# A change to a kernel

A Trainium2 kernel in raw Bass. Each change is traced through the code before it is run; then its result is given, and at the end why.

## The inputs

From the reference program:

~~~python
D_MODEL = 1024
BATCH = 1
SEQ = 256
DEPTH = 2
GRID_W = 64
CTX_LEN = 256
RET_HEADS = 4
RET_DK = 128
RET_DV = 256
RET_CHUNK = 128
RET_GAMMA_EXP0 = 5
NA_HEADS = 8
NA_DH = 64
NA_KH_MAX = 8
NA_KW = 16
FOU_GROUPS = 4
FOU_DG = 128
N_BRANCH = 3
D_FF = 2816
ROPE_BASE = 10000.0
LN_EPS = 1e-6
RET_QK_W = RET_HEADS * RET_DK
RET_V_W = RET_HEADS * RET_DV
NA_W = NA_HEADS * NA_DH
FOU_W = FOU_GROUPS * FOU_DG
SPLIT_SIZES = (RET_QK_W, RET_QK_W, RET_V_W, RET_V_W, NA_W, NA_W, NA_W, FOU_W, N_BRANCH * D_MODEL)
SPLIT_POINTS = tuple(sum(SPLIT_SIZES[:i + 1]) for i in range(len(SPLIT_SIZES) - 1))
D_IN = sum(SPLIT_SIZES)
DEEPNORM_ALPHA = (2 * DEPTH) ** 0.25
DEEPNORM_BETA = (8 * DEPTH) ** -0.25
kernel_name = 'hybrid_retention_natten_fnet_prefix_trunk'
~~~

The reference program's inputs, by name, type and shape:

~~~text
x: float32 [1, 256, 1024]
c: float32 [1, 1024]
ctx: float32 [1, 256, 1024]
c_ctx: float32 [1024]
ada_w: float32 [2, 1024, 9216]
ada_b: float32 [2, 9216]
ln_w: float32 [2, 3, 1024]
ln_b: float32 [2, 3, 1024]
ffa_w1: float32 [2, 1024, 2816]
ffa_w3: float32 [2, 1024, 2816]
ffa_w2: float32 [2, 2816, 1024]
mix_w_in: float32 [2, 1024, 8192]
ret_decay_logit: float32 [2, 2, 4]
ret_gn_w: float32 [2, 1024]
ret_gn_b: float32 [2, 1024]
ret_w_out: float32 [2, 1024, 1024]
na_rpb: float32 [2, 8, 15, 31]
na_w_out: float32 [2, 512, 1024]
fou_w_out: float32 [2, 512, 1024]
mix_w_o: float32 [2, 1024, 1024]
ffb_w1: float32 [2, 1024, 2816]
ffb_w3: float32 [2, 1024, 2816]
ffb_w2: float32 [2, 2816, 1024]
~~~

## The kernel

This version passes the check below. Parts that the changes do not touch are left out, as marked.

~~~python
import itertools
from contextlib import ExitStack
import concourse.bass as bass
from concourse import mybir
F32 = mybir.dt.float32
F32R = mybir.dt.float32r
ALU = mybir.AluOpType
ACT = mybir.ActivationFunctionType
AXX = mybir.AxisListType.X
P = 128
D = 1024
KD = D // P
SEQ = CTX = 256
TOK = SEQ + CTX
NT = TOK // P
LT = SEQ // P
DEPTH = 2
FF = 2816
KF = FF // P
# ... lines 20 to 26 left out
EPS = 1e-6
# ... lines 28 to 30 left out
RING = 4
TAIL = RING
# ... lines 33 to 77 left out
def trunk(nc, io, out):
# ... lines 79 to 81 left out
    with ctx:
        def sem(name):
            return ctx.enter_context(nc.semaphore(name))
        def sb(name, shape, dt=F32, scope=ctx):
            return scope.enter_context(nc.sbuf_tensor(name, shape, dt))
        ps = ctx.enter_context(nc.psum_tensor("ps", [P, 8, 512], F32))
        adaT = sb("adaT", [P, DEPTH, 72])
        modT = sb("modT", [P, 2, 2, KD, 2])
# ... lines 90 to 101 left out
        st = sb("st", [P, 2, 2, 12])
        mv = sb("mv", [P, 2, NT, 4])
        vmean = sb("vmean", [P, 2, RH])
        rvs = sb("rvs", [P, 36, LT])
        rve, nhalf = rvs[:, 0:4], rvs[:, 4]
# ... lines 107 to 109 left out
        x = sb("x_res", [P, NT, D])
        raw = sb("raw", [P, RING, UN])
        wh = sb("wh", [P, RING, UN], F32R)
        wl = sb("wl", [P, RING, UN], F32R)
# ... lines 114 to 121 left out
        with Scope() as s:
            lnw, lnb = sb("lnw", [P, D], scope=s), sb("lnb", [P, D], scope=s)
            tA, tB = sb("tA", [P, 2, D], scope=s), sb("tB", [P, 2, D], scope=s)
            adarow = tA[0:72, 1, 0:2 * P].rearrange("p (l c) -> p l c", l=DEPTH)
            pad = tA[0:NH * RPB_R, 0, 0:DEPTH * TAB].rearrange("p (l c) -> p l c", l=DEPTH)
        with Scope() as s:
            rv = sb("rv", [P, NT, RH * DV], scope=s)
# ... lines 129 to 132 left out
        with Scope() as s:
            nkq = sb("nkq", [P, 2, 4, TOK], scope=s)
            nv = sb("nv", [P, NT, NH * DH], scope=s)
# ... lines 136 to 143 left out
        with Scope() as mix:
# ... lines 145 to 160 left out
            with Scope() as s:
                bias = sb("bias", [P, 2, LT, SEQ], scope=s)
# ... lines 163 to 165 left out
            with Scope() as s:
                ol = sb("ol", [P, KD, TOK], F32R, scope=s)
        tab = nc.dram_tensor("rpb_table", [DEPTH, NH, RPB_R, TAB], F32).ap()
        loaded = [sem(f"loaded{i}") for i in range(RING)]
        w_rounded, w_split, unit_done = sem("w_rounded"), sem("w_split"), sem("unit_done")
        c_in, ident_in, const_in, pad_zero, pad_in, tab_in, dist_in, dft_in, adab_in = [
            sem(n) for n in ("c_in", "ident_in", "const_in", "pad_zero", "pad_in", "tab_in", "dist_in", "dft_in", "adab_in")]
        x_in, tables_set, c_sig, c_silu = [sem(n) for n in ("x_in", "tables_set", "c_sig", "c_silu")]
        lg_abs, lg_exp, lg_ready = sem("lg_abs"), sem("lg_exp"), sem("lg_ready")
        ada_loaded = [sem(f"ada_loaded{i}") for i in range(AR)]
# ... lines 176 to 183 stand in the diff
        rg_sig, rg_silu = sem("rg_sig"), sem("rg_silu")
        rope_mm, rope_done = sem("rope_mm"), sem("rope_done")
        dec_arg, dec_exp, dec_ready = sem("dec_arg"), sem("dec_exp"), sem("dec_ready")
        rv_tile, nv_tile, r_score, r_prob, r_out, r_sq, r_raw, r_var, r_vare, r_rstd, r_spread, r_taken, r_fin = [
            sem(n) for n in ("rv_tile", "nv_tile", "r_score", "r_prob", "r_out", "r_sq", "r_raw", "r_var", "r_vare", "r_rstd", "r_spread", "r_taken", "r_fin")]
        f_one, f_onec, f_two, f_hi, f_lo = [sem(n) for n in ("f_one", "f_onec", "f_two", "f_hi", "f_lo")]
        bias_in = [sem(f"bias_in{i}") for i in range(2)]
        bias_masked = sem("bias_masked")
        n_score, n_max, n_exp, n_jd, n_turn, n_turnc, n_out, n_hi, n_lo = [
# ... lines 193 to 199 stand in the diff
        def htiles(i):
            return NT if i < SUBS - 1 else LT
        def post0(i):
            return sum(tiles(j) for j in range(i))
        def pre0(i):
            return sum(htiles(j) for j in range(i))
        def both(i):
            return tiles(i) == NT
        def y_tiles(i):
            return i
        OUT_BANKS = ((6, 0, 2, 4), (6, 0, 2, 4), (2, 4, 6, 0), (6, 0, 2, 4), (6, 0), (2, 4))
        def h_bank(i, t):
            return OUT_BANKS[i - 1][t] if i else (2, 4, 6, 0)[t]
        def in_banks(i):
            return [h_bank(i, t) + j for t in range(LT) for j in range(2)]
# ... lines 215 to 239 left out
        def streams(i):
            return 2 if tiles(i) == NT else 1
# ... lines 242 to 253 left out
        def chunk_streams(s, w):
            return streams(s) if w == 2 else htiles(s) // LT
# ... lines 256 to 260 left out
        def load_bias(queue, l, h):
            for r in range(ROWS):
# ... lines 263 to 265 left out
                queue.dma_start(bias[part:part + GRID_W, h % 2, r // 2, :].rearrange("p (r c) -> p r c", r=ROWS), src)\
# ... lines 267 to 269 left out
        def _(sp):
            def unit(u, src):
                if u >= N_FIRST + RING:
                    sp.wait_ge(w_split, u - RING + 1)
                elif u >= RING:
                    sp.wait_ge(unit_done, u - RING + 1)
                s = u % RING
# ... lines 277 to 290 left out
            def rows(w, c0, n, k0=0, k1=KD):
                return w[k0 * P:k1 * P, bass.ds(c0, n)].rearrange("(k p) n -> p k n", p=P)
# ... lines 293 to 297 left out
            def ln_params(i):
# ... lines 299 to 301 left out
                elif i >= 1:
# ... lines 303 to 305 left out
            def ffn(i):
# ... lines 307 to 323 left out
                for q in range(KF * (2 if both(i) else 1)):
                    k0 = q % KF
                    unit(u + q, w2[k0 * P:(k0 + 1) * P, :].rearrange("(k p) n -> p k n", p=P))
# ... lines 327 to 375 left out
                sp.dma_start(out[0, t * P:(t + 1) * P, :], x[:, t, :]).then_inc(stored, 16)
            sp.wait_ge(stored, 16 * LT)
        @block.scalar
        def _(act):
            A = nc.scalar
            def rounded(u):
                if u >= END:
                    return
                s = u % RING
# ... lines 385 to 396 stand in the diff
                b = h_bank(i, t)
                y = ps[:, b:b + 2].rearrange("p a n -> p (a n)").rearrange("p (k n) -> p k n", k=KD)
                s = t // LT
                for k in range(KD):
# ... lines 401 to 407 stand in the diff
                sh_ = (stage_m if i % 3 == 1 else stage_f)[0]
                half, k0 = divmod(q, n)
                if q >= TAIL:
                    act.wait_ge(unit_done, u + q - TAIL + 1)
                if i % 3 == 1:
                    act.wait_ge(g_sum, 5 + 40 * (i // 3) + 5 * (k0 + 1))
                else:
                    act.wait_ge(ff_mul, 2 + ff0(i) + half_step(i, k0, half) + 1)
                A.activation(sh_[:, q % TAIL], src[:, k0, half * SEQ:(half + 1) * SEQ], ACT.Copy).then_inc(stage_hi, 1)
            def down(i, u, src, n):
                for q in range(TAIL, n * (2 if both(i) else 1)):
# ... lines 419 to 470 stand in the diff
                f, b = 2 * l * RH + h, (2 * l + 1) * RH + h
                act.wait_ge(dec_arg, RH * l + h + 1)
                if RH * l + h >= 1:
                    act.wait_ge(dec_ready, RH * l + h)
                A.activation(dec[:, h % 2, 0:2], dec[:, h % 2, 0:2], ACT.Exp)
                A.activation(dec2[:], dist[:, 2], ACT.Exp, scale=small[:, 5, f:f + 1])
                A.activation(dec[:, h % 2, 2:4], dist[:, 3], ACT.Exp, scale=small[:, 5, b:b + 1]).then_inc(dec_exp, 1)
            def retention(l):
                items, b = r_items[l], r0[l]
# ... lines 480 to 482 left out
                for t, (h, s) in enumerate(items):
# ... lines 484 to 489 left out
                    A.activation(rq2[:, t % 2], y, ACT.Square).then_inc(r_sq, 1)
                    A.copy(kq[:, h::4, s * SEQ:(s + 1) * SEQ], y).then_inc(r_raw, 1)
            def attention(l, N):
                items, b = n_items[l], n0[l]
                per = len(items) // NH
                for t in range(len(items) + 4):
                    if t < len(items):
# ... lines 497 to 500 left out
                        A.activation(prob[:, t % 3, 0:n], ps[:, SCORE_BANKS[t % 3], 0:n], ACT.Exp, bias=nmax[:, t % 3, 1:2],
                                     accum_out=nmax[:, t % 3, 2:3]).then_inc(n_exp, 1)
                    if 2 <= t < len(items) + 2:
# ... lines 504 to 507 left out
                            act.wait_ge(n_out, b + v - 1)
                        A.copy(probT[:, v % 2, 0:n], ps[:, 2 + v % 2, 0:n]).then_inc(n_turnc, 1)
                    if 0 <= t - (len(items) - RING) < RING:
                        rounded(AT["merge", l] + t - (len(items) - RING))
                    if t >= 4 and (t - 3) % (2 * per) == 0:
                        pr = (t - 3) // (2 * per) - 1
                        act.wait_ge(n_out, b + 2 * per * (pr + 1))
                        A.copy(ah[:, pr, 0:N], ps[:, 4 + pr % 2, 0:N]).then_inc(n_hi, 1)
            def mixer(l):
                i, N = 3 * l + 1, mid(l)
# ... lines 518 to 531 stand in the diff
                act.dma_start(dft_n[:], io["k_dft_n"]).then_inc(dft_in, 16)
                for p in range(4):
                    act.wait_ge(in_copied, 4 + in0[l] + max(n for n, (r, a, b) in enumerate(ret_steps(l)) if r // 2 == p) + 1)
                    if p >= 2:
                        act.wait_ge(rg_silu, 4 * l + p - 1)
                    A.activation(rp[:, p % 2].rearrange("p a n -> p (a n)").rearrange("p (a n) -> p a n", a=2)[:, :, 0:N],
                                 rgz[:, 2 * p:2 * p + 2, 0:N], ACT.Sigmoid).then_inc(rg_sig, 1)
                act.wait_ge(lg_ready, 1)
                decay(l, 0)
                u = AT["rv", l]
                for k in range(KD):
                    rounded(u + 4 + k)
                retention(l)
                u = AT["fu", l]
                for j in range(4):
                    rounded(u + 4 + j)
                for t, (gr, s) in enumerate(f_items[l]):
                    act.wait_ge(f_two, f0[l] + t + 1)
                    A.copy(fh[:, gr, s * SEQ:(s + 1) * SEQ], ps[:, 6 + t % 2, 0:SEQ]).then_inc(f_hi, 1)
# ... lines 551 to 554 left out
                for j in range(8):
                    rounded(u + 4 + j)
                u = AT["nv", l]
                for t in range(NT):
                    act.wait_ge(*((nv_tile, (NT - 1) * l + t + 1) if t < NT - 1 else (unit_done, u + 4)))
                    A.copy(nv[:, t], ps[:, t]).then_inc(nv_copied, 1)
                attention(l, N)
                for p in range(2):
                    A.copy(oh[:, 4 * p:4 * p + 4, 0:N], rgz[:, 4 * p:4 * p + 4, 0:N]).then_inc(o_hi, 1)
                u = AT["merge", l]
                def gate(v, mm, w):
                    act.wait_ge(unit_done, v + 2 * w + 1)
                    act.wait_ge(g_sum, 40 * l + 5 * mm + 2 * w + 1)
                    A.activation(sg[:, w, 0:N], ps[:, (0, 2, 5)[w], 0:N], ACT.Sigmoid).then_inc(g_sig, 1)
                for mm in range(KD):
                    v = u + 5 * mm
                    rounded(v + 4)
                    gate(v, mm, 0)
                    rounded(v + 5)
                    rounded(v + 6)
                    gate(v, mm, 1)
                    rounded(v + 7)
                    rounded(v + 8)
# ... lines 578 to 589 left out
            A.activation(c2s, c2[:], ACT.Sigmoid).then_inc(c_sig, 1)
# ... lines 591 to 608 left out
            A.activation(small[:, 0], lgt[:], ACT.Abs).then_inc(lg_abs, 1)
            act.wait_ge(lg_abs, 1)
            A.activation(small[:, 1], small[:, 0], ACT.Exp, scale=-1.0).then_inc(lg_exp, 1)
            for l in range(DEPTH):
                ffn(3 * l)
                begin(3 * l + 1, AT["ret_in", l])
                mixer(l)
                begin(3 * l + 2, AT["w13", 3 * l + 2])
                ffn(3 * l + 2)
                if 3 * l + 3 < SUBS:
                    begin(3 * l + 3, AT["w13", 3 * l + 3])
# ... lines 620 to 640 stand in the diff
                        if post and t < tiles(i - 1):
                            pool.wait_ge(post_stat, post0(i - 1) + t + 1)
                            rstd(0, t, post_rstd)
                    for t in range(LT * s, LT * s + LT):
                        if pre and t < htiles(i):
                            pool.wait_ge(pre_stat, pre0(i) + t + 1)
                            rstd(1, t, pre_rstd)
            G.memset(pad, 0.0).then_inc(pad_zero, 1)
            G.memset(mean256[:], 1.0 / DV)
            G.memset(nhalf, -0.5).then_inc(tables_set, 1)
            norm(0, False, True)
            for l in range(DEPTH):
                norm(3 * l + 1, True, True)
                for t in range(len(r_items[l])):
                    pool.wait_ge(r_vare, r0[l] + t + 1)
                    G.tensor_tensor(rve[:, t % 4], rve[:, t % 4], nhalf, ALU.pow).then_inc(r_rstd, 1)
                for h in range(NH):
                    pool.wait_ge(bias_in[h % 2], 16 * ROWS * (l * NH // 2 + h // 2 + 1))
                    b = bias[:, h % 2].rearrange("p q (r c) -> p (q r) c", c=GRID_W)
                    G.tensor_tensor(b, b, wmask[:].unsqueeze(1).broadcast_to([P, LT * ROWS, GRID_W]), ALU.add)\
                     .then_inc(bias_masked, 1)
                norm(3 * l + 2, True, True)
                norm(3 * l + 3, True, 3 * l + 3 < SUBS)
        @block.vector
        def _(dve):
            V = nc.vector
            steps = [0]
            def link(ins):
                steps[0] += 1
                ins.then_inc(dve_step, 1)
                dve.wait_ge(dve_step, steps[0])
            def f(ap):
                return ap.bitcast(F32)
            def split(u):
# ... lines 675 to 677 left out
                s = u % RING
                V.tensor_tensor(wl[:, s, :], raw[:, s, :], f(wh[:, s, :]), ALU.subtract).then_inc(w_split, 1)
            def ada(i, n):
# ... lines 681 to 683 left out
                for st in range(chunk_streams(s, w)):
                    c = c2[:, st, kt:kt + 1]
                    if kt == 0:
                        if m:
                            dve.wait_ge(ada_mm, ada_sums(i) + (0, gate_halves(i + 1) - gate_halves(i), gate_halves(i + 1) - gate_halves(i) + 1)[n // KD])
                        ins = V.tensor_scalar(acc[:, st], araw[:, m % AR], c, None, ALU.mult)
                    else:
                        dve.wait_ge(ada_step, ada_ops[m - 1] + st + 1)
                        ins = V.scalar_tensor_tensor(out=acc[:, st], in0=araw[:, m % AR], scalar=c, in1=acc[:, st], op0=ALU.mult, op1=ALU.add)
                    ins.then_inc(ada_step, 1)
            def take_gates(i, st, banks):
                dve.wait_ge(gbias_in, 16 * (i + 1))
                for h in range(2):
                    dve.wait_ge(ada_mm, ada_sums(i) + 2 * st + h + 1)
                    w = slice(h * 512, (h + 1) * 512)
                    V.scalar_tensor_tensor(out=gateB[:, st, w], in0=ps[:, banks[h], :], scalar=float(DV), in1=gbias[:, w], op0=ALU.mult,
                                           op1=ALU.add).then_inc(gate_ready, 1)
            def take_mods(s, w, bank, scale):
                ns = htiles(s) // LT
# ... lines 703 to 705 left out
                V.scalar_tensor_tensor(out=modT[:, s % 2, w, :, 0:ns], in0=y[:, :, 0:ns], scalar=scale, in1=b, op0=ALU.mult,
                                       op1=ALU.add).then_inc(mods_ready, 1)
            def turned_mods(i, w):
                t = i + 1
                ns = htiles(t) // LT
                c = t % 3 * 3 * KD + w * KD
                dve.wait_ge(ada_mm, ada_sums(i + 1) - 1 + w)
                for st in range(ns):
                    b0 = free_bank(i, st)
                    y = ps[:, b0:b0 + 2].rearrange("p a n -> p (a n)").rearrange("p (k n) -> p k n", k=KD)
                    ins = V.tensor_reduce(modT[:, t % 2, w, :, st], y, AXX, ALU.add)
                link(ins)
                m = modT[:, t % 2, w, :, 0:ns]
                b = adaT[:, t // 3, c:c + KD].unsqueeze(2).broadcast_to([P, KD, ns])
                V.tensor_tensor(m, m, b, ALU.add).then_inc(mods_ready, 1)
            def next_mods(i, w, bank):
                dve.wait_ge(ada_mm, ada_sums(i + 1) - 1 + w)
                take_mods(i + 1, w, bank, float(DV))
            def stats(src, which, t, done):
# ... lines 725 to 731 stand in the diff
                dve.wait_ge(ln_in, 32 * i)
                if t == (LT if both(k) else 0):
                    dve.wait_ge(y_tile, y_tiles(k) + 1)
                else:
                    dve.wait_ge(unit_done, u + n * (1 + t // LT))
                dve.wait_ge(gate_ready, gate_halves(i))
                link(V.scalar_tensor_tensor(out=a, in0=ps[:, b:b + 2].rearrange("p a n -> p (a n)"),
                                            scalar=1.0 if k % 3 == 1 else 0.5, in1=gateB[:, t // LT], op0=ALU.mult, op1=ALU.mult))
                link(V.scalar_tensor_tensor(out=a, in0=x[:, t], scalar=ALPHA, in1=a, op0=ALU.mult, op1=ALU.add))
                stats(a, 0, t, post_stat)
            def front(i, t):
                a = tA[:, t % 2]
                dve.wait_ge(post_rstd, post0(i - 1) + t + 1)
                link(V.scalar_tensor_tensor(out=a, in0=a, scalar=mv[:, 0, t, 0:1], in1=lnw[:], op0=ALU.subtract, op1=ALU.mult))
                V.scalar_tensor_tensor(out=x[:, t], in0=a, scalar=mv[:, 0, t, 2:3], in1=lnb[:], op0=ALU.mult,
                                       op1=ALU.add).then_inc(x_ready, 1)
                if i < SUBS and t < htiles(i):
                    dve.wait_ge(x_ready, post0(i - 1) + t + 1)
                    stats(x[:, t], 1, t, pre_stat)
            def rest(i, t):
                dve.wait_ge(h_hi, pre0(i) + t + 1)
                V.tensor_tensor(hl[:, :, t * P:(t + 1) * P], tB[:, t % 2].rearrange("p (k n) -> p k n", k=KD),
                                f(hh[:, :, t * P:(t + 1) * P]), ALU.subtract).then_inc(h_lo, 1)
            def first_norm():
                ada(-1, 0)
                dve.wait_ge(x_in, 16 * NT)
                for t in range(NT):
# ... lines 759 to 764 stand in the diff
                dve.wait_ge(adab_copied, 1)
                for l in range(DEPTH):
                    b = adaT[:, l].rearrange("p (s w k) -> p s w k", w=3, k=KD)[:, :, 1, :]
                    ins = V.tensor_scalar(b, b, 1.0, None, ALU.add)
                link(ins)
                dve.wait_ge(unit_done, N_FIRST)
                take_mods(0, 1, 7, 1.0)
                dve.wait_ge(ada_mm, 1)
# ... lines 773 to 786 stand in the diff
                residual(i, 0)
                residual(i, 1)
# ... lines 789 to 796 stand in the diff
                sh_, sl_ = stage_m if i % 3 == 1 else stage_f
                half, k0 = divmod(q, n)
                dve.wait_ge(stage_hi, stage0(i) + q + 1)
                V.tensor_tensor(sl_[:, q % TAIL], src[:, k0, half * SEQ:(half + 1) * SEQ], f(sh_[:, q % TAIL]),
                                ALU.subtract).then_inc(stage_lo, 1)
            def down(i, u, src, n):
                for q in range(TAIL, n * (2 if both(i) else 1)):
                    split(u + q)
                    stage(i, src, n, q)
                    if both(i):
                        k0 = q - n
                        if k0 == 4:
                            residual(i + 1, 0)
                        if k0 == (6 if n == KF else 5):
                            residual(i + 1, 1)
# ... lines 812 to 818 stand in the diff
                            rest(i + 1, 1)
            def ffn(i):
                u, m = AT["w13", i], ff0(i)
                B, steps = in_banks(i), ffn_steps(i)
                n_ada, n = KD * len(chunks(i)), 0
                pace, gate_step = (FFN_ADA, 12) if i + 1 < SUBS else (LAST_ADA, 9)
                for q, (p, lo, hi) in enumerate(steps):
# ... lines 826 to 831 stand in the diff
                        if q == 0:
# ... lines 833 to 845 stand in the diff
                    dve.wait_ge(ff_gate, m + q + 1)
                    dve.wait_ge(unit_done, v + 2)
                    V.tensor_tensor(g[:, p, lo:hi], sgb, ps[:, B[2 * j + 1], lo:hi], ALU.mult).then_inc(ff_mul, 1)
                    if q == gate_step:
                        for st in range(streams(i)):
                            b0 = free_bank(i, st)
                            take_gates(i, st, (b0, b0 + 1))
                    if i + 1 < SUBS and q in (17, 22):
                        turned_mods(i, (q - 17) // 5)
# ... lines 855 to 859 left out
            def rope(l, j, k, bank):
                t = kq[:, k, 0:SEQ]
                dve.wait_ge(rope_mm, 8 * l + j + 1)
                V.tensor_tensor(rq2[:, j % 2, 0], ps[:, bank, 0:SEQ], ropeS[:], ALU.mult)
                link(V.tensor_tensor(t, t, ropeC[:], ALU.mult))
                V.tensor_tensor(t, t, rq2[:, j % 2, 0], ALU.add).then_inc(rope_done, 1)
            def dec_first(l, h):
                ff_, bb = 2 * l * RH + h, (2 * l + 1) * RH + h
                d = dec[:, h % 2, 0:2]
                link(V.tensor_scalar(d, dist[:, 0], small[:, 5, ff_:ff_ + 1], None, ALU.mult))
                V.scalar_tensor_tensor(out=d, in0=dist[:, 1], scalar=small[:, 5, bb:bb + 1], in1=d, op0=ALU.mult,
                                       op1=ALU.add).then_inc(dec_arg, 1)
# ... lines 872 to 875 left out
            def retention(l):
                items, b = r_items[l], r0[l]
                per = len(items) // RH
                def probs(t):
                    h, s = items[t]
                    if t % per == 0:
                        dve.wait_ge(dec_exp, RH * l + h + 1)
                        V.tensor_tensor(dec[:, h % 2, 2:4], dec[:, h % 2, 2:4], dec2[:], ALU.add).then_inc(dec_ready, 1)
# ... lines 884 to 889 left out
                    V.scalar_tensor_tensor(out=rp[:, t % 2, 0:n], in0=y, scalar=float(DK ** -0.5), in1=dec[:, h % 2, 0:n],
                                           op0=ALU.mult, op1=ALU.mult).then_inc(r_prob, 1)
                def variance(t):
                    dve.wait_ge(r_var, b + t + 1)
                    V.tensor_scalar(rve[:, t % 4], ps[:, 6, 0:LT], EPS, None, ALU.add).then_inc(r_vare, 1)
                def finish(t):
# ... lines 896 to 899 left out
                    for a in range(2):
                        k = 2 * h + a
                        ins = V.scalar_tensor_tensor(out=kq[:, 4 * a + h, w], in0=ps[:, 7, 0:SEQ], scalar=gnw[:, l, k:k + 1],
                                                     in1=kq[:, 4 * a + h, w], op0=ALU.mult, op1=ALU.mult)
                    ins.then_inc(r_taken, 1)
                    dve.wait_ge(r_taken, b + t + 1)
                    for a in range(2):
                        k = 2 * h + a
                        ins = V.scalar_tensor_tensor(out=rgz[:, k, w], in0=kq[:, 4 * a + h, w], scalar=gnb[:, l, k:k + 1],
                                                     in1=rgz[:, k, w], op0=ALU.add, op1=ALU.mult)
# ... lines 910 to 922 left out
            def attention(l, N):
                items, b = n_items[l], n0[l]
                per = len(items) // NH
                def invert(t):
# ... lines 927 to 929 left out
                    link(V.reciprocal(nmax[:, t % 3, 3:4], nmax[:, t % 3, 2:3]))
                    V.tensor_scalar(jd[:, t % 3], flip[:] if items[t][1] == 0 else ident[:], nmax[:, t % 3, 3:4], None,
                                    ALU.mult).then_inc(n_jd, 1)
                def maximum(t):
# ... lines 934 to 936 left out
                    if s == 0:
                        if q == 0:
                            dve.wait_ge(bias_masked, NH * l + h + 1)
                        link(V.tensor_tensor(y[:, 0:SEQ], y[:, 0:SEQ], bias[:, h % 2, q], ALU.add))
                    link(V.tensor_reduce(nmax[:, t % 3, 0:1], y[:, 0:key_n(items[t])], AXX, ALU.max))
                    V.tensor_scalar(nmax[:, t % 3, 1:2], nmax[:, t % 3, 0:1], -1.0, None, ALU.mult).then_inc(n_max, 1)
                for t in range(len(items) + 4):
# ... lines 944 to 947 left out
                    if t >= 4 and (t - 3) % (2 * per) == 0:
                        pr = (t - 3) // (2 * per) - 1
                        dve.wait_ge(n_hi, 4 * l + pr + 1)
                        V.tensor_tensor(al[:, pr, 0:N], ps[:, 4 + pr % 2, 0:N], f(ah[:, pr, 0:N]), ALU.subtract).then_inc(n_lo, 1)
                    if 0 <= t - (len(items) - RING) < RING:
                        split(AT["merge", l] + t - (len(items) - RING))
# ... lines 954 to 956 left out
            def mixer(l):
                i, N = 3 * l + 1, mid(l)
                u = AT["ret_in", l]
                B = in_banks(i)
                for n, slot in enumerate(ret_slots(l)):
                    bank = B[n % 4]
                    if slot[0] == "rope":
                        rope(l, slot[1], slot[2], bank)
                        continue
                    _, n, r, lo, hi = slot
                    if n == 0:
# ... lines 968 to 975 stand in the diff
                        rest(i, 3)
                    split(u + n + 4)
                    dst = rgz[:, r, lo:hi] if r < KD else kq[:, r - KD, lo:hi]
                    dve.wait_ge(unit_done, u + n + 1)
                    V.tensor_copy(dst, ps[:, bank, lo:hi]).then_inc(in_copied, 1)
                for p in range(4):
                    dve.wait_ge(rg_sig, 4 * l + p + 1)
                    w = rgz[:, 2 * p:2 * p + 2, 0:N]
                    V.tensor_tensor(w, w, rp[:, p % 2].rearrange("p a n -> p (a n)").rearrange("p (a n) -> p a n", a=2)[:, :, 0:N],
                                    ALU.mult).then_inc(rg_silu, 1)
# ... lines 986 to 989 left out
                for t in range(NT):
                    if t < NT - 1:
                        dve.wait_ge(rv_tile, (NT - 1) * l + t + 1)
# ... lines 993 to 996 left out
                    link(V.tensor_reduce(m, y, AXX, ALU.add))
                    link(V.tensor_scalar(m, m, 1.0 / DV, None, ALU.mult))
                    V.tensor_tensor(rv[:, t].rearrange("p (h n) -> p h n", h=RH), y,
                                    m.unsqueeze(2).broadcast_to([P, RH, DV]), ALU.subtract).then_inc(rv_copied, 1)
# ... lines 1001 to 1004 left out
                for t in range(len(f_items[l]) + 1):
# ... lines 1006 to 1010 left out
                    if t >= 1:
                        gr, s = f_items[l][t - 1]
                        dve.wait_ge(f_hi, f0[l] + t)
                        V.tensor_tensor(fl[:, gr, s * SEQ:(s + 1) * SEQ], ps[:, 6 + (t - 1) % 2, 0:SEQ],
                                        f(fh[:, gr, s * SEQ:(s + 1) * SEQ]), ALU.subtract).then_inc(f_lo, 1)
# ... lines 1016 to 1020 left out
                for j in range(4):
# ... lines 1022 to 1024 left out
                    ins = V.tensor_scalar(d[:, 0:SEQ].rearrange("p (r c) -> p r c", c=GRID_W)[:, :, ::-1],
                                          ps[:, j, 0:SEQ].rearrange("p (r c) -> p r c", c=GRID_W), DH ** -0.5, None, ALU.mult)
                    if N > SEQ:
                        ins = V.tensor_scalar(d[:, SEQ:TOK], ps[:, j, SEQ:TOK], DH ** -0.5, None, ALU.mult)
                    ins.then_inc(in_copied, 1)
                    ada(i, 4 + j)
                for st in range(streams(i)):
                    take_gates(i, st, (6 - 2 * st, 7 - 2 * st))
# ... lines 1033 to 1035 left out
                for p in range(2):
                    dve.wait_ge(o_hi, 2 * l + p + 1)
                    V.tensor_tensor(ol[:, 4 * p:4 * p + 4, 0:N], rgz[:, 4 * p:4 * p + 4, 0:N], f(oh[:, 4 * p:4 * p + 4, 0:N]),
                                    ALU.subtract).then_inc(o_lo, 1)
                dve.wait_ge(o_lo, 2 * l + 2)
                u = AT["merge", l]
                for mm in range(KD):
                    v, q = u + 5 * mm, 5 + 40 * l + 5 * mm
                    z = rgz[:, mm, 0:N]
                    def gated(w, out, bank, uu):
                        dve.wait_ge(g_sig, 3 + 24 * l + 3 * mm + w + 1)
                        dve.wait_ge(unit_done, v + uu)
                        V.tensor_tensor(out, sg[:, w, 0:N], ps[:, bank, 0:N], ALU.mult).then_inc(g_sum, 1)
# ... lines 1049 to 1053 left out
                    for n, (w, bank) in enumerate(((1, 3), (2, 4))):
# ... lines 1055 to 1061 left out
                        V.tensor_tensor(z, z, sg[:, w, 0:N], ALU.add).then_inc(g_sum, 1)
# ... lines 1063 to 1076 left out
            V.tensor_tensor(c2[:], c2[:], c2s, ALU.mult).then_inc(c_silu, 1)
# ... lines 1078 to 1080 left out
            link(V.tensor_scalar(small[:, 2], small[:, 1], 2.0, None, ALU.add))
            link(V.reciprocal(small[:, 3], small[:, 2]))
            link(V.tensor_tensor(small[:, 2], small[:, 1], small[:, 3], ALU.mult))
            link(V.tensor_tensor(small[:, 3], small[:, 2], small[:, 2], ALU.mult))
            link(V.tensor_scalar(small[:, 4], small[:, 3], 1.0 / 15, None, ALU.mult))
            for c in (13, 11, 9, 7, 5, 3):
                link(V.scalar_tensor_tensor(out=small[:, 4], in0=small[:, 4], scalar=1.0 / c, in1=small[:, 3],
                                            op0=ALU.add, op1=ALU.mult))
            link(V.tensor_scalar(small[:, 4], small[:, 4], 1.0, -2.0, ALU.add, ALU.mult))
            link(V.tensor_tensor(small[:, 4], small[:, 4], small[:, 2], ALU.mult))
            V.scalar_tensor_tensor(out=small[:, 5], in0=lgt[:], scalar=0.0, in1=small[:, 4], op0=ALU.min,
                                   op1=ALU.add).then_inc(lg_ready, 1)
# ... lines 1093 to 1101 left out
        def _(pe):
# ... lines 1103 to 1109 left out
            def form_a(u, bank, src, n, kts=KD, row=0, last=True, n0=0):
                s = u % RING
# ... lines 1112 to 1119 left out
            def first(u):
                s = u % RING
                pe.wait_ge(loaded[s], 16 * (u // RING + 1))
# ... lines 1123 to 1126 left out
            def ada_gates(i, st, banks):
                pe.wait_ge(ada_step, ada_ops[ada0(i) + KD])
                for h in range(2):
                    T.matmul(ps[:, banks[h], :], mean256[:], acc[:, st, h * 512:(h + 1) * 512], start=True, stop=True).then_inc(ada_mm, 1)
            def ada_mods(i, w, bank):
                pe.wait_ge(ada_step, ada_ops[ada0(i) + (w + (2 if i >= 0 else 1)) * KD])
                for k in range(KD):
                    for st in range(htiles(i + 1) // LT):
                        c = 2 * (w * KD + k) + st
                        ins = T.matmul(ps[:, bank, c:c + 1], acc[:, st, k * P:(k + 1) * P], mean256[:, 0:1], start=True, stop=True)
                ins.then_inc(ada_mm, 1)
            def ada_turns(i, w):
                pe.wait_ge(ada_step, ada_ops[ada0(i) + (w + 2) * KD])
                for st in range(htiles(i + 1) // LT):
                    for k in range(KD):
                        ins = T.transpose(ps[:, free_bank(i, st) + k // 4, (k % 4) * P:(k % 4 + 1) * P], acc[:, st, k * P:(k + 1) * P], ident[:])
                ins.then_inc(ada_mm, 1)
            def turn(i, t):
                b = h_bank(i, t)
                pe.wait_ge(pre_norm, pre0(i) + t + 1)
                for k in range(KD):
                    ins = T.transpose(ps[:, b + k // 4, (k % 4) * P:(k % 4 + 1) * P], tB[:, t % 2, k * P:(k + 1) * P], ident[:])
                ins.then_inc(h_turned, 1)
            def down(i, u, n):
                sh_, sl_ = stage_m if i % 3 == 1 else stage_f
                l = i // 3
                def product(q, t, first=False, last=False):
                    s, c = (u + q) % RING, t % LT * P
# ... lines 1155 to 1162 left out
                if i % 3 == 1:
                    pe.wait_ge(g_sum, 5 + 40 * l + 5 * (KD - 1) + 1)
                    pe.wait_ge(mods_ready, 2 * (i + 1) + 1)
                total = 2 * n if both(i) else n
                for q in range(total - TAIL):
                    half, k0 = divmod(q, n)
                    staged(q)
                    if q == n:
                        if i % 3 == 1:
                            pe.wait_ge(g_sum, 5 + 40 * (l + 1))
                            pe.wait_ge(mods_ready, 2 * (i + 2))
                        else:
                            pe.wait_ge(ff_mul, 2 + ff0(i) + len(ffn_steps(i)))
                    if n == KF and half:
                        if k0 == 10:
                            turn(i + 1, 0)
                        if k0 == 12:
                            turn(i + 1, 1)
                    for t in range(LT * half, LT * half + LT):
                        ins = product(q, t, first=k0 == 0, last=k0 == n - 1)
                    ins.then_inc(unit_done, 1)
                t0 = LT if both(i) else 0
                for t in range(t0, t0 + LT):
                    for q in range(total - TAIL, total):
# ... lines 1187 to 1191 left out
                        elif q == total - 1:
                            ins.then_inc(y_tile, 1)
            def ffn(i):
# ... lines 1195 to 1200 left out
                pe.wait_ge(h_lo, pre0(i) + LT)
                for q, (p, lo, hi) in enumerate(ffn_steps(i)):
                    v, j = u + 2 * q, q % 2
                    if hi == TOK and lo == 0:
                        pe.wait_ge(h_lo, pre0(i + 1))
                    pe.wait_ge(ff_mul, m + q + 1)
                    form_a(v, B[2 * j], src, hi, n0=lo)
                    if htiles(i) == NT and q in ((1, 2) if i == 0 else (3, 5)):
                        turn(i, q + 1 if i == 0 else 2 + q // 4)
                    if q == gate_step:
                        for st in range(streams(i)):
                            b0 = free_bank(i, st)
                            ada_gates(i, st, (b0, b0 + 1))
# ... lines 1214 to 1216 left out
                    if i + 1 < SUBS and q == 22:
                        pe.wait_ge(mods_ready, 2 * i + 3)
# ... lines 1219 to 1221 left out
                if i + 1 < SUBS:
                    pe.wait_ge(mods_ready, 2 * (i + 2))
                down(i, AT["w2", i], KF)
            def token_form(u, n, width_, tile_done, order, banks_free, between={}):
                kt_per = UN // width_
                def product(k, t):
                    s = (u + k) % RING
# ... lines 1229 to 1243 left out
                for t in range(NT):
                    if n == TAIL:
                        banks_free(t)
                    for k in range(n - TAIL, n):
# ... lines 1248 to 1250 left out
                        if t == NT - 1:
                            ins.then_inc(unit_done, 1)
                        elif k == n - 1:
# ... lines 1254 to 1256 left out
            def retention(l):
                items, b = r_items[l], r0[l]
                def scores(t):
# ... lines 1260 to 1262 left out
                    for j, kt in enumerate(range(NT) if s == 0 else range(LT, NT)):
# ... lines 1264 to 1267 left out
                def values(t):
# ... lines 1269 to 1272 left out
                    kts = list(range(NT) if s == 0 else range(LT, NT))
# ... lines 1274 to 1296 left out
                pe.wait_ge(rv_copied, NT * l + 1)
                scores(0)
                pe.wait_ge(rv_copied, NT * (l + 1))
# ... lines 1300 to 1317 left out
            def attention(l):
# ... lines 1319 to 1336 left out
                def values(t):
# ... lines 1338 to 1343 left out
                    kts = list(range(NT) if s == 0 else range(LT, NT))
# ... lines 1345 to 1355 left out
            def mixer(l):
# ... lines 1357 to 1364 left out
                pe.wait_ge(h_lo, pre0(i) + LT)
                for m, slot in enumerate(slots):
# ... lines 1367 to 1378 left out
                    if n == X_UNITS:
                        pe.wait_ge(h_lo, pre0(i + 1))
# ... lines 1381 to 1424 left out
                token_form(AT["nv", l], 4, 512, nv_tile, range(NT), nv_banks,
                           {1 + st: lambda st=st: ada_gates(i, st, (6 - 2 * st, 7 - 2 * st)) for st in range(streams(i))})
                pe.wait_ge(nv_copied, NT * (l + 1))
# ... lines 1428 to 1453 left out
            for u in range(RING):
# ... lines 1455 to 1459 left out
            for u in range(RING, N_FIRST):
# ... lines 1461 to 1464 left out
            pe.wait_ge(mods_ready, 2)
# ... lines 1466 to 1480 left out
    C, S = np.zeros((P, SEQ), f32), np.zeros((P, SEQ), f32)
# ... lines 1482 to 1530 left out
~~~

## The check

Each version is built for the chip and then run in the instruction-level simulator with its race detector on. The run must end, and the outputs must be finite and agree with the reference within bounds. A version can fail by a data race, a semaphore race, a deadlock, NaN or inf, wrong values, a read of memory that it has not written, or a refusal by the build. The simulator fills memory that was never written with NaN and refuses most reads of bytes that still belong to an earlier tile.

## Change 1, to the kernel above

~~~diff
--- before.py
+++ after.py
@@ -176,8 +176,8 @@
         ada_step, adab_turned, adab_copied, adab_ready = [sem(n) for n in ("ada_step", "adab_turned", "adab_copied", "adab_ready")]
         gbias_in, first_mm, ada_mm, gate_ready, mods_ready = [sem(n) for n in ("gbias_in", "first_mm", "ada_mm", "gate_ready", "mods_ready")]
         y_tile, ln_in, post_stat, post_rstd, x_ready = [sem(n) for n in ("y_tile", "ln_in", "post_stat", "post_rstd", "x_ready")]
-        pre_stat, pre_rstd, pre_norm, h_turned, h_mod, h_hi, h_lo = [
-            sem(n) for n in ("pre_stat", "pre_rstd", "pre_norm", "h_turned", "h_mod", "h_hi", "h_lo")]
+        pre_stat, pre_rstd, pre_norm, h_turned, h_mod, h_mod_odd, h_hi, h_lo = [
+            sem(n) for n in ("pre_stat", "pre_rstd", "pre_norm", "h_turned", "h_mod", "h_mod_odd", "h_hi", "h_lo")]
         ff_sig, ff_gate, ff_mul = sem("ff_sig"), sem("ff_gate"), sem("ff_mul")
         stage_hi, stage_lo = sem("stage_hi"), sem("stage_lo")
         in_copied, rv_copied, nv_copied = sem("in_copied"), sem("rv_copied"), sem("nv_copied")
@@ -193,7 +193,7 @@
             sem(n) for n in ("n_score", "n_max", "n_exp", "n_jd", "n_turn", "n_turnc", "n_out", "n_hi", "n_lo")]
         o_hi, o_lo = sem("o_hi"), sem("o_lo")
         g_sig, g_sum = sem("g_sig"), sem("g_sum")
-        dve_step, pool_step = sem("dve_step"), sem("pool_step")
+        dve_step = sem("dve_step")
         stored = sem("stored")
         def tiles(i):
             return NT if i < SUBS - 2 else LT
@@ -385,12 +385,6 @@
                 act.wait_ge(loaded[s], 16 * (u // RING + 1))
                 act.wait_ge(unit_done, u - RING + 1)
                 A.activation(wh[:, s, :], raw[:, s, :], ACT.Copy).then_inc(w_rounded, 1)
-            def normalise(i, t):
-                act.wait_ge(pre_rstd, pre0(i) + t + 1)
-                if t >= LT:
-                    act.wait_ge(h_lo, pre0(i) + t - LT + 1)
-                A.activation(tB[:, t % 2], x[:, t], ACT.Identity, scale=mv[:, 1, t, 2:3],
-                             bias=mv[:, 1, t, 3:4]).then_inc(pre_norm, 1)
             def modulate(i, t):
                 act.wait_ge(mods_ready, 2 * (i + 1))
                 act.wait_ge(h_turned, pre0(i) + t + 1)
@@ -401,7 +395,11 @@
                     ins = A.activation(tB[:, t % 2, k * P:(k + 1) * P], y[:, k], ACT.Identity, scale=modT[:, i % 2, 1, k, s:s + 1],
                                        bias=modT[:, i % 2, 0, k, s:s + 1])
                 ins.then_inc(h_mod, 1)
-                act.wait_ge(h_mod, pre0(i) + t + 1)
+                act.wait_ge(h_mod, (pre0(i) + t) // 2 + 1)
+                high(i, t)
+            def high(i, t):
+                if t % 2:
+                    act.wait_ge(h_mod_odd, (pre0(i) + t) // 2 + 1)
                 A.activation(hh[:, :, t * P:(t + 1) * P], tB[:, t % 2].rearrange("p (k n) -> p k n", k=KD),
                              ACT.Copy).then_inc(h_hi, 1)
             def stage(i, u, src, n, q):
@@ -419,52 +417,39 @@
                     rounded(u + q)
                     stage(i, u, src, n, q)
                     if n == KF and both(i):
-                        if q == n + 11:
-                            normalise(i + 1, 0)
                         if q == n + 13:
-                            normalise(i + 1, 1)
-                        if q == n + 14:
                             modulate(i + 1, 0)
-                        if q == n + 16:
-                            modulate(i + 1, 1)
+                        if q == n + 15:
+                            high(i + 1, 1)
             def begin(i, u):
                 if i and i % 3 != 2 and both(i - 1):
                     for j in range(RING):
                         rounded(u + j)
                     return
-                if i == 0:
-                    normalise(i, 0)
-                    normalise(i, 1)
-                    for j in range(RING):
-                        rounded(u + j)
-                else:
-                    for t in range(LT):
-                        normalise(i, t)
-                        for j in range(2):
-                            rounded(u + 2 * t + j)
+                for j in range(RING):
+                    rounded(u + j)
                 modulate(i, 0)
-                modulate(i, 1)
+                high(i, 1)
             def ffn(i):
                 u, m = AT["w13", i], ff0(i)
                 B, steps = in_banks(i), ffn_steps(i)
                 for q, (p, lo, hi) in enumerate(steps):
                     v, j = u + 2 * q, q % 2
                     if i == 0:
-                        if q == 0:
-                            normalise(i, 2)
-                            normalise(i, 3)
-                        if q in (1, 2):
-                            modulate(i, q + 1)
-                    elif htiles(i) == NT and q in (3, 5):
-                        normalise(i, 2 + q // 4)
+                        if q == 1:
+                            modulate(i, 2)
+                        if q == 4:
+                            high(i, 3)
+                    elif htiles(i) == NT and q == 6:
+                        high(i, 3)
                     if q >= len(steps) - TAIL:
                         stage(i, AT["w2", i], g, KF, q - (len(steps) - TAIL))
                     rounded(v + 4)
                     act.wait_ge(unit_done, v + 1)
                     act.wait_ge(ff_mul, m + q + 1)
                     A.activation(sgf[:, j, lo:hi], ps[:, B[2 * j], lo:hi], ACT.Sigmoid).then_inc(ff_sig, 1)
-                    if i and htiles(i) == NT and q in (3, 5):
-                        modulate(i, 2 + q // 4)
+                    if i and htiles(i) == NT and q == 3:
+                        modulate(i, 2)
                     rounded(v + 5)
                 down(i, AT["w2", i], g, KF)
             def decay(l, h):
@@ -518,14 +503,10 @@
                 u = AT["ret_in", l]
                 for j in range(RET[l]):
                     rounded(u + 4 + j)
-                    if j == 6:
-                        normalise(i, 2)
                     if j == 7:
                         modulate(i, 2)
-                    if j == 8:
-                        normalise(i, 3)
-                    if j == 12:
-                        modulate(i, 3)
+                    if j == 13:
+                        high(i, 3)
                 act.wait_ge(h_lo, pre0(i + 1))
                 act.dma_start(dist[:], io["k_dist"]).then_inc(dist_in, 16)
                 act.dma_start(dft_d[:], io["k_dft_d"]).then_inc(dft_in, 16)
@@ -620,21 +601,9 @@
         @block.gpsimd
         def _(pool):
             G = nc.gpsimd
-            steps = [0]
-            def link(ins):
-                steps[0] += 1
-                ins.then_inc(pool_step, 1)
-                pool.wait_ge(pool_step, steps[0])
             def rstd(which, t, done):
                 m = mv[:, which, t]
-                link(G.tensor_scalar(m[:, 1:2], m[:, 1:2], EPS, None, ALU.add))
-                ins = G.tensor_tensor(m[:, 2:3], m[:, 1:2], nhalf[:, 0:1], ALU.pow)
-                if which == 0:
-                    ins.then_inc(done, 1)
-                    return
-                link(ins)
-                link(G.tensor_tensor(m[:, 3:4], m[:, 0:1], m[:, 2:3], ALU.mult))
-                G.tensor_scalar(m[:, 3:4], m[:, 3:4], -1.0, None, ALU.mult).then_inc(done, 1)
+                G.tensor_tensor(m[:, 2:3], m[:, 1:2], nhalf[:, 0:1], ALU.pow).then_inc(done, 1)
             def norm(i, post, pre):
                 for s in range(2):
                     for t in range(LT * s, LT * s + LT):
@@ -725,7 +694,23 @@
                 for k in range(2):
                     ins = V.bn_stats(st[:, which, t % 2, 6 * k:6 * k + 6], src[:, k * 512:(k + 1) * 512])
                 link(ins)
-                V.bn_aggr(mv[:, which, t, 0:2], st[:, which, t % 2, 0:12]).then_inc(done, 1)
+                link(V.bn_aggr(mv[:, which, t, 0:2], st[:, which, t % 2, 0:12]))
+                V.tensor_scalar(mv[:, which, t, 1:2], mv[:, which, t, 1:2], EPS, None, ALU.add).then_inc(done, 1)
+            def normalise(i, t):
+                dve.wait_ge(pre_rstd, pre0(i) + t + 1)
+                if t >= LT:
+                    dve.wait_ge(h_lo, pre0(i) + t - LT + 1)
+                V.tensor_scalar(tB[:, t % 2], x[:, t], mv[:, 1, t, 0:1], mv[:, 1, t, 2:3], ALU.subtract, ALU.mult).then_inc(pre_norm, 1)
+            def modulate(i, t):
+                dve.wait_ge(mods_ready, 2 * (i + 1))
+                dve.wait_ge(h_turned, pre0(i) + t + 1)
+                b = h_bank(i, t)
+                y = ps[:, b:b + 2].rearrange("p a n -> p (a n)").rearrange("p (k n) -> p k n", k=KD)
+                s = t // LT
+                for k in range(KD):
+                    ins = V.tensor_scalar(tB[:, t % 2, k * P:(k + 1) * P], y[:, k], modT[:, i % 2, 1, k, s:s + 1],
+                                          modT[:, i % 2, 0, k, s:s + 1], ALU.mult, ALU.add)
+                ins.then_inc(h_mod_odd, 1)
             def residual(i, t):
                 k, a, b = i - 1, tA[:, t % 2], OUT_BANKS[i - 1][t]
                 u, n = (AT["wo", k // 3], KD) if k % 3 == 1 else (AT["w2", k], KF)
@@ -759,6 +744,8 @@
                     stats(x[:, t], 1, t, pre_stat)
                     ada(-1, 1 + t)
                 for n in range(1 + NT, KD):
+                    if n < 1 + NT + LT:
+                        normalise(0, n - 1 - NT)
                     ada(-1, n)
                 dve.wait_ge(adab_turned, DEPTH)
                 V.tensor_copy(adaT[:].rearrange("p l r -> p (l r)"), ps[:, 6, 0:DEPTH * 72]).then_inc(adab_copied, 1)
@@ -773,14 +760,18 @@
                 take_mods(0, 0, 1, float(DV))
                 for j in range(RING):
                     split(N_FIRST + j)
+                modulate(0, 1)
                 for t in range(LT):
                     rest(0, t)
             def begin(i, u):
                 if both(i - 1):
+                    if i % 3 == 2:
+                        normalise(i, 1)
                     residual(i, 2)
                     for j in range(RING):
                         split(u + j)
                     if i % 3 == 2:
+                        modulate(i, 1)
                         for t in range(LT):
                             rest(i, t)
                     return
@@ -789,8 +780,11 @@
                 front(i, 0)
                 front(i, 1)
                 if i < SUBS:
+                    normalise(i, 0)
+                    normalise(i, 1)
                     for j in range(RING):
                         split(u + j)
+                    modulate(i, 1)
                     for t in range(LT):
                         rest(i, t)
             def stage(i, src, n, q):
@@ -812,7 +806,12 @@
                         if k0 == (8 if n == KF else 6):
                             front(i + 1, 0)
                         if k0 == (10 if n == KF else 7):
+                            normalise(i + 1, 0)
                             front(i + 1, 1)
+                        if k0 == 11:
+                            normalise(i + 1, 1)
+                        if k0 == 14:
+                            modulate(i + 1, 1)
                         if k0 == 16:
                             rest(i + 1, 0)
                         if k0 == 18:
@@ -826,6 +825,11 @@
                     v, j = u + 2 * q, q % 2
                     sgb = sgf[:, j, lo:hi]
                     if i == 0:
+                        if q == 0:
+                            normalise(i, 2)
+                            normalise(i, 3)
+                        if q == 3:
+                            modulate(i, 3)
                         if q in (4, 5):
                             rest(i, q - 2)
                     elif htiles(i) == NT:
@@ -833,13 +837,18 @@
                             residual(i, 3)
                         if q in (1, 3):
                             front(i, 2 + q // 2)
+                        if q == 2:
+                            normalise(i, 2)
                         if q == 4:
+                            normalise(i, 3)
                             rest(i, 2)
                     if q >= len(steps) - TAIL:
                         stage(i, g, KF, q - (len(steps) - TAIL))
                     split(v + 4)
                     dve.wait_ge(ff_sig, m + q + 1)
                     V.tensor_tensor(sgb, sgb, ps[:, B[2 * j], lo:hi], ALU.mult).then_inc(ff_gate, 1)
+                    if i and htiles(i) == NT and q == 5:
+                        modulate(i, 3)
                     if i and htiles(i) == NT and q == 6:
                         rest(i, 3)
                     split(v + 5)
@@ -968,8 +977,14 @@
                         residual(i, 3)
                     if n == 2:
                         front(i, 2)
+                    if n == 4:
+                        normalise(i, 2)
                     if n == 5:
                         front(i, 3)
+                    if n == 7:
+                        normalise(i, 3)
+                    if n == 12:
+                        modulate(i, 3)
                     if n == 10:
                         rest(i, 2)
                     if n == 14:
~~~

### Trace

1. Hunks in order.
 - Semaphores: `h_mod_odd` is added and `pool_step` is removed.
 - ACT: `normalise` is dropped. `modulate` now serves even tiles and `high` copies `tB` to `hh`. Calls move in `down`, `begin`, `ffn` and `mixer`.
 - Pool: `link` is dropped. `rstd` becomes one `pow` on `mv[..,1:2]` and `nhalf`.
 - DVE: `stats` adds EPS. New `normalise` writes `tB`, and new `modulate` reads PSUM and writes `tB` for odd tiles. Calls are placed in `first_norm`, `begin`, `down`, `ffn` and the mixer.

2. Counts. Each `pre0(i)` is a sum of 4s and one 2, so it is even. On ACT, `modulate` runs for t=0 and 2 and waits `(pre0(i) + t) // 2 + 1`. For i=0 this gives 1, 2, and for i=1 (pre0=4) it gives 3, 4. DVE raises `h_mod_odd` for t=1 and 3, and `high(i,3)` in sub 0 waits (0+3)//2+1 = 2. Sub 5 has two tiles, hence one increment of each. `h_hi` still rises once per tile in tile order, so `rest` keeps its thresholds. Each semaphore has one incrementing engine. The counts close.

3. Arithmetic and operands. `V.tensor_scalar(tB[:, t % 2], x[:, t], mv[:, 1, t, 0:1], mv[:, 1, t, 2:3], ALU.subtract, ALU.mult)` is (x-mean)*rstd, the old identity in another form. The odd modulate is y*scale+shift. Both pointer scalars are F32; the Trainium skill's vector engine page asks that two in one instruction share a dtype. Only one tensor input comes from PSUM and output goes to SBUF, which is legal.

4. Is `mv` settled when read? `link(V.bn_aggr(...))` precedes the EPS add, and that add raises `done`, which Pool awaits. Pool writes column 2 and raises `pre_rstd`, which DVE awaits. Column 3 has no reader left. `x[:, t]` is covered by the wait before `stats`: on `x_in` for sub 0, on `x_ready` for the later subs. This closes.

5. Start, sub 0. In `first_norm`, n=5 and n=6 call `normalise(0,0)` and `normalise(0,1)`. PE transposes into banks 2,3 and 4,5. ACT reads 2,3 and DVE reads 4,5, so the two readers do not share a bank. Could the splits block? ACT now does four `rounded` before `modulate(0,0)`, and DVE splits four before `modulate(0,1)`, which agrees. `high(0,1)` waits for DVE, and `rest(0,0)` needs only the earlier `high` inside `modulate(0,0)`.

6. `ffn(0)`. DVE q=0 writes tiles 2 and 3 after `h_lo` 1 and 2, both produced by `rest` before. PE turns at q=1 and 2. ACT modulates tile 2 at q=1, and DVE modulates tile 3 at q=3. ACT copies tile 3 at q=4, and `rest` runs at q=4 and 5. PE at q=2 does not need DVE's step 3. No cycle.

7. `ffn(i)` for subs 2 and 3. `normalise(i,2)` is at q=2, PE's turn at q=3, and ACT's modulate after sigmoid 3. DVE q=4 runs `normalise(i,3)`, then `rest(i,2)`. PE turns tile 3 after `form_a` at q=5; its units u+10 and u+11 were split at q=3. DVE modulates at q=5, ACT copies at q=6 before its sigmoid, and DVE `rest(i,3)` comes after that sigmoid. Pool's order is post 2, post 3, pre 2, pre 3. `front(i,3)` comes at q=3 and `residual(i,3)` comes before the q=1 `front` in the code. No cycle shows.

8. `down` into subs 1 and 3. `residual` is at k0=4 and 6, `front` at 8 and 10, and `normalise` at 10 and 11. PE turns at 10 and 12. ACT modulates at 13 and DVE at 14. ACT copies at 15, and `rest` is at 16 and 18. Each wait looks back at an earlier trip. For sub 2, `normalise(2,0)` is at k0=7 and `normalise(2,1)` opens `begin`, before `residual(2,2)`. Sub 5 normalises both after its fronts. These close.

9. Mixer. DVE normalises at n=4 and 7 and modulates tile 3 at n=12. ACT copies at j=13, and `rest(i,3)` is at n=14. Rounding u+17 needs unit 13 done, and PE can reach unit 13 once unit 11 is copied out of the shared bank. PE's turn slots are left out. The old ACT positions (after unit 12 at latest) are compatible with DVE having copied 0 to 11.

10. `tB` reuse. PE's reading of a slot ends before `h_turned`, which both modulates await. ACT's even modulate awaits its own `h_mod`, and the odd copy awaits `h_mod_odd`. The slot is refilled after `h_lo`, or for t<LT by DVE itself after its last `rest`, with DVE's waits on its own later increments (`ff_gate` or `dve_step`) between. This closes.

11. What did the removed Pool `link` also order? Pool runs `G.memset(nhalf, -0.5).then_inc(tables_set, 1)` and then `norm(0, False, True)`. Old first trip: wait `pre_stat` 1, a `tensor_scalar` not touching `nhalf`, then `pool.wait_ge(pool_step, 1)`, and only then the `pow` reading `nhalf[:, 0:1]`. That self-wait stood between the memset and its reader. The new first trip is wait `pre_stat` 1, then `pow`.

12. Does `pre_stat` carry the order? It is raised by DVE in `stats` for x tile 0. Waits before it are `x_in`, the first ada input and the c chain, from DMA and ACT. None printed depends on `tables_set`. The first PE-dependent waits in `first_norm`, `adab_turned` and `unit_done`, come after all four stats. DVE's opening lines are left out, so a hidden order is possible but not shown.

13. Is Pool program order enough? The skill's GPSIMD page says consecutive Pool instructions are no barrier between cores; here each core reads its own 16 partitions, which is milder than the warned case. Still, the passing code put a semaphore between every dependent Pool pair, and the skill does not state that a same-core read needs none. The memset's completion is awaited by nothing printed on Pool or ahead of `pre_stat`. Pool now has no wait on its own work at all.

14. Weighing. Counts, banks, slot reuse and trip order close. The edge left open is the read of `nhalf` by the `pow`s of the first norm, on the printed lines ordered with its memset by no semaphore. It would be met at the first norm, on every schedule, if the detector asks for a semaphore within Pool. The forecast is a race there, with considerable doubt because of the left-out opening lines.

Verdict before the run: it fails with a data race (chance of passing: 48 in 100).

### Result

The version failed with a data race.

~~~text
RaceCondition: Single-core race (core 0)
READ(rvs) without proper synchronization with prior op WRITE(rvs) which is Pool instruction #7, but this READ is only synchronized with Pool instructions through #4.
Prior Instruction I-4955 :  PL Memset out=[dt.float32@rvs_set+8:[[72, 128], [1, 2]]] mode=Const constant=3204448256  update:S[tables_set]++1
Current Instruction I-4957 :  PL TensorTensor wait:S[pre_stat]>=1 out=[dt.float32@mv_set+18:[[32, 128], [1, 1]]] in=[dt.float32@mv_set+17:[[32, 128], [1, 1]], dt.float32@rvs_set+8:[[72, 128], [1, 1]]] op=AluOpType.pow  update:S[pre_rstd]++1
~~~

## Trying a fix

Step 11 found this fault. Pool #7 is the memset of `nhalf` inside `rvs`, raising `tables_set`; the first `pow` waits only on `pre_stat` 1, so Pool is covered through #4. The removed `pool_step` wait ordered them; `tables_set` can do so once, before every later `pow`.

~~~diff
--- before.py
+++ after.py
@@ -618,4 +618,5 @@
             G.memset(mean256[:], 1.0 / DV)
             G.memset(nhalf, -0.5).then_inc(tables_set, 1)
+            pool.wait_ge(tables_set, 1)
             norm(0, False, True)
             for l in range(DEPTH):
~~~

The wait places the memset's completion before every `pow` in `rstd` and in the retention trips, all on Pool. It depends on nothing but the memset, so it adds no cycle, and it adds no increment. If a left-out line also raised `tables_set`, a count of 1 might not name the memset; the message shows a plain increment by 1. A later fault in the moved `tB` work could still be hidden by this early stop. Passing is likely. Chance of passing: 82 in 100.

The patched version passed the check.

The passing run shows that, once the memset of `nhalf` is ordered before the `pow` instructions that read it, the check finds no further fault; the version was not run on a chip. The patch cures the fault with one wait at Pool's start and keeps every part of the change. It gives up only the chance for Pool to go on before its memset completes. No left-out line raised the count in a way that the check refused.

## Why change 1 failed

The deciding rule is the checker's: Pool program order does not order a write before a later read. Before the change, the first trip's `pool.wait_ge(pool_step, 1)` stood between memset and `pow`, though the EPS add it served never touched `nhalf`.

Chip harm is unclear. Both operands span 128 partitions from the same start, so each core reads what it wrote itself, while the Trainium skill's GPSIMD page warns of partitions written by a different core.

The trace in hindsight. The forecast was right, at close to even odds. Steps 11 and 12 decided it.

Step 2 is false in "a sum of 4s and one 2": for subs 0 to 5, `pre0(i)` is 4i, with no 2. It is still even.

Step 8 is incomplete in "`down` into subs 1 and 3": `both(3)` also holds, so sub 4 takes that path too. It is false in "Each wait looks back at an earlier trip": PE's `turn(i + 1, 0)` at `k0 == 10` waits for `normalise(i + 1, 0)`, which DVE runs in its own trip `k0 == 10`. That closes no cycle on the printed lines.

Step 12 rested on left-out DVE lines and step 9 on left-out PE turn slots. The result settles step 12's hidden-order doubt and step 13's question for the checker, not for the chip. The patched version, which keeps the rest of the change, settles the order doubts of steps 7 to 9 in the simulator.

To carry over. When a self-wait is removed from a Pool queue, list every earlier write or read on that queue that it ordered, constants set by `memset` included, and find what now orders each later access that conflicts with it.
